# A change to a kernel

A Trainium2 kernel in raw Bass for eight cores. Each change is traced through the code before it is run; then its result is given, and at the end why.

## The inputs

From the reference program:

~~~python
D_MODEL = 1024
BATCH = 1
SEQ = 1024
DEPTH = 1
MEM_LEN = 256
HEAD_DIM = 64
POOL_WINDOWS = (2, 4, 8, 16)
POOL_GROUPS = len(POOL_WINDOWS)
POOL_WIDTH = D_MODEL // 4
POOL_CH = POOL_WIDTH // POOL_GROUPS
SB_WIDTH = D_MODEL // 2
SB_HEADS = SB_WIDTH // HEAD_DIM
MEM_HEADS = 4
MEM_WIDTH = D_MODEL // 4
MEM_HEAD_DIM = MEM_WIDTH // MEM_HEADS
MIX_WIDTH = POOL_WIDTH + SB_WIDTH + MEM_WIDTH
IN_SPLITS = (POOL_WIDTH, POOL_WIDTH, SB_WIDTH, SB_WIDTH, SB_WIDTH, SB_WIDTH, MEM_WIDTH, MEM_WIDTH)
IN_WIDTH = sum(IN_SPLITS)
Q_BLOCK = 128
EPS = 1e-6
DEPTH_2 = 2
N_A = DEPTH_2 // 2
N_B = DEPTH_2 - N_A
CONV_CH = D_MODEL
CONV_W = 3
N_HEADS = D_MODEL // HEAD_DIM
N_KV_HEADS = 4
GROUP = N_HEADS // N_KV_HEADS
WINDOW = 128
BLOCK = 128
ROT_DIM = HEAD_DIM // 4
ROPE_THETA = 500000.0
NEG_INF = -1e30
_drawn_inputs = setup_inputs
def setup_inputs(seed=0):
    out = dict(first_inputs(seed))
    for name, value in second_inputs(seed + 1).items():
        if name != "x":
            out[name + "_2"] = value
    return out
def setup_inputs(seed=0):
    import zlib
    import numpy as np
    out = dict(_drawn_inputs(seed))
    spreads = {}
    factors = {'norm_g': 3.92,
     'mem_norm_g': 8.0,
     'q_norm_g': 8.0,
     'k_norm_g': 8.0,
     'ln_a_2': 2.787,
     'ln_kv_2': 8.0,
     'k_norm_2': 8.0,
     'ln_b_2': 8.0,
     'q_norm_2': 8.0,
     'sinks_2': 64.0}
    for name, (base, spread) in spreads.items():
        noise = np.random.default_rng([zlib.crc32(name.encode()), seed]).standard_normal(out[name].shape)
        drawn = base * np.exp(spread * noise) if base else spread * noise
        out[name] = __import__('jax').numpy.asarray(drawn.astype(out[name].dtype))
    for name, factor in factors.items():
        out[name] = (out[name] * factor).astype(out[name].dtype)
    return out
~~~

## The kernel

This version passes the check below. Parts that the changes do not touch are left out, as marked.

~~~python
import numpy as np
import concourse.bass as bass
from concourse import mybir
from contextlib import ExitStack
F32 = mybir.dt.float32
F32R = mybir.dt.float32r
U32 = mybir.dt.uint32
ACT = mybir.ActivationFunctionType
ALU = mybir.AluOpType
AX = mybir.AxisListType.X
CORES = 8
P = 128
D = 1024
KC = D // P
S = 1024
# ... lines 16 to 19 left out
W = BAND + CONV_HALO
# ... lines 21 to 40 left out
B_PG = (24, 25)
B_MG = (26, 27)
B_OUT1 = 28
B_CONV = 36
B_OUT2 = 68
B_K2 = 76
B_V2 = 78
B_Q2 = 80
B_Z2 = 88
B_OUT3 = 96
NBLK = 104
EARLY = 4
LATE = 6
LAST = (6, 7, 4, 5, 0, 1, 2, 3)
FIRST = LATE + 2
STAGE1 = (B_K[1], B_Q[1], B_K[2], B_Q[2], B_K[3], B_Q[3]) + B_MQ + B_SG[0:2] + tuple(range(B_MEM, B_MEM + 4)) \
    + B_SG[2:4] + B_PV + B_PG + B_MG
OUT_SLOTS = (2, 3, 0, 1, 4, 5)
IN_ORDER = B_V + (B_K[0], B_Q[0]) + STAGE1 + tuple(range(B_OUT1, NBLK))
assert sorted(IN_ORDER) == list(range(NBLK))
def slot_of(b):
    if b in B_V:
        return B_V.index(b)
    if b in (B_K[0], B_Q[0]):
        return FIRST + b
    if b in STAGE1:
        return STAGE1.index(b) % EARLY
    return OUT_SLOTS[(b - B_OUT1) % LATE] if b < B_Q2 else LAST[(b - B_Q2) % len(LAST)]
SLOT = [slot_of(b) for b in range(NBLK)]
SLOT_TURN, SLOT_LAST = [0] * NBLK, [None] * NBLK
for _n, _b in enumerate(IN_ORDER):
    _same = [a for a in IN_ORDER[:_n] if SLOT[a] == SLOT[_b]]
    SLOT_TURN[_b] = 1 + sum(a not in B_V for a in _same)
    SLOT_LAST[_b] = _same[-1] if _same else None
TOKEN_BANKS = (0, 1, 2, 3, 4, 5)
USES = [(f"v{j}", b) for j, b in enumerate(TOKEN_BANKS)]
USES += [("vtok", 6), ("v6", 7), ("v7", 6), ("xnorm0", 0), ("xnorm1", 1), ("k00", 2), ("k01", 3), ("q0", 4)]
_ring = ["k10", "k11", "q1", "k20", "k21", "h0a", "h0b", "q2", "k30", "k31", "q3", "mq0", "mq1", "sg0", "sg1", "h1a",
         "h1b", "qs0", "qs1", "mnorm", "mk0", "mk1", "mv0", "mv1", "ht0", "ht1", "sg2", "mvturn", "mksum", "sg3", "pv0",
         "ha", "pv1", "pg0", "S0", "S1", "S2", "S3", "pg1", "S4", "S5", "mg0", "mg1", "T0", "T1", "A0", "T2", "A1", "T3",
         "pm0", "A2", "T4", "pm1", "T5", "A3", "A4", "A5"]
# ... lines 82 to 88 stand in the diff
         ("bq1", 0), ("bq2", 4), ("bq3", 6), ("qr0", 7), ("bz0", 0), ("s0", 1), ("sb0", 2),
         ("bz1", 7), ("qr1", 4), ("bz2", 0), ("s1", 5), ("sb1", 6), ("t0", 3), ("tb0", 4), ("s2", 1), ("sb2", 2),
         ("bz3", 0), ("a0", 7), ("t1", 3), ("tb1", 4), ("s3", 5), ("sb3", 6), ("a1", 7), ("t2", 3), ("tb2", 4),
         ("f0", 2), ("f1", 5), ("f2", 6), ("a2", 7), ("zt0", 0), ("zt1", 1), ("t3", 3), ("tb3", 4), ("a3", 7),
         ("f3", 3)]
BANK = dict(USES)
Z_BANK, TURN_BANK, VALUE_BANK = 4, 6, 7
BLOCK_USE = dict(enumerate(("mk0", "mk1", "mv0", "mv1"), B_MEM))
for _p in range(PAIRS):
    BLOCK_USE.update({B_K[_p]: f"k{_p}1", B_Q[_p]: f"q{_p}", B_V[_p]: "v7", B_SG[_p]: f"sg{_p}"})
for _c in range(2):
    BLOCK_USE.update({B_MQ[_c]: f"mq{_c}", B_PV[_c]: f"pv{_c}", B_PG[_c]: f"pg{_c}", B_MG[_c]: f"mg{_c}",
                      B_K2 + _c: f"bk{_c}", B_V2 + _c: f"bv{_c}"})
for _c in range(KC):
    BLOCK_USE.update({B_OUT1 + _c: f"o{_c}", B_OUT2 + _c: f"p{_c}"})
    BLOCK_USE.update({B_CONV + 4 * _c + _m: f"c{_c}{_m}" for _m in range(4)})
    BLOCK_USE.update({_b + _c: f"{_n}{_c // 2}" for _b, _n in ((B_Q2, "bq"), (B_Z2, "bz"), (B_OUT3, "f"))})
assert sorted(BLOCK_USE) == list(range(NBLK))
assert len(BANK) == len(USES)
TURN = {n: sum(BANK[m] == BANK[n] for m in list(BANK)[:i + 1]) for i, n in enumerate(BANK)}
C_ID, C_BLK, C_PERM, C_ONES, C_LATE, C_ZERO, C_END = 0, 128, 256, 384, 512, 640, 768
V_G1, V_GM, V_GA, V_GKV, V_GB, V_CONV, V_PS, V_QG, V_KG, V_QG2, V_KG2, V_SINK, V_EPS, V_END = (
    0, 8, 16, 24, 32, 40, 64, 66, 67, 68, 69, 70, 86, 88)
X_MIX_HI, X_MIX_LO, X_H1_HI, X_H1_LO, X_Y = 0, W, 0, W, 2 * W
MIX_ORDER = (2, 3, 4, 0, 1, 6, 5, 7)
GATE_ORDER = (2, 3, 4, 5, 0, 1, 6, 7)
VECTOR_LOWS = (B_OUT1 + 1, B_OUT1 + 2) + tuple(b for b in range(B_K2 + 1, NBLK, 2) if b != B_Q2 + 3)
SCALE_AFTER = (B_Z2 + 4, B_OUT3, B_OUT3 + 1, B_OUT3 + 2)
VECTOR_STEPS = (
    "late_ready halo_key acc_done mk_raw mq_norm0 mv_raw mq_norm1 mv_stack mq_stack0 mq_stack1 mk_norm "
    "k2_raw k2_norm v2_raw k2_rot "
    "win_ready k2_stack q2_sum0 q2_rot0 q2_sum1 q2_stack0 v2_stack q2_rot1 q2_stack1").split()
SCALAR_STEPS = (
    "mq_sq0 mq_sq1 mq_r m_r mk_sq mq_hi0 mq_hi1 mv_hi mk_r mk_hi "
    "r_own k2_sq k2_r k2_hi q2_sq0 q2_r0 v2_hi q2_sq1 q2_hi0 q2_r1 q2_hi1 "
    "z2_raw z2_act").split()
def unit(u):
    return u // 4, u // 2 % 2, u % 2
def own_queries(u):
    return slice(CONV_HALO, W - OWN) if unit(u)[1] else slice(W - OWN, W)
def first_col(u):
# ... lines 130 to 137 left out
def build(nc, xT, memT, wall, poolw, consts, vecs, gainq, cnt, win, rope, ropeq, out):
    ctx = ExitStack()
    with ctx:
# ... lines 141 to 143 left out
        xh, xl = at("xh", 0, [KC, S], F32R), at("xl", 32, [KC, S], F32R)
# ... lines 145 to 160 left out
        xs = at("xs", 96, [KC, W], F32)
        rbc, cst = at("rbc", 128, [S], F32), at("cst", 132, [C_END], F32)
        later, never = at("later", 135, [P], F32R), at("never", 135.5, [P], F32R)
        vec = at("vec", 136, [V_END], F32)
# ... lines 165 to 185 left out
        mx, mh, ml = xw[:, :, 0:M], xh[:, :, 0:M], xl[:, :, 0:M]
# ... lines 187 to 190 left out
        qs = [xl[:, c, 0:2 * W].rearrange("p (h t) -> p h t", h=2) for c in range(2)]
        mt = [xw[:, 2 + n, 0:2 * M].rearrange("p (a b) -> p a b", a=2) for n in range(4)]
        mt += [at(f"mt{n}", 176.25 + 2 * (n - 4), [2, M], F32)[:, :, :] for n in (4, 5)]
        mph = [xl[:, a, 0:HALF].rearrange("p (a b) -> p a b", a=4) for a in (6, 2)]
        mpl = [xl[:, a, 0:HALF].rearrange("p (a b) -> p a b", a=4) for a in (7, 3)]
# ... lines 196 to 202 left out
        sqx, ssx = at("sqx", D0 + 21.5, [W], F32), at("ssx", D0 + 22.5625, [W], F32)
# ... lines 204 to 225 left out
        q2s = xl[:, :, 512:768].rearrange("p c (h t) -> p c h t", h=2)
        ps = ctx.enter_context(nc.psum_tensor("ps", [P, 8, HALF], F32))
# ... lines 228 to 231 left out
        eps = vec[:, V_EPS:V_EPS + 1]
        sems = {}
        def sig(name):
            if name not in sems:
                sems[name] = ctx.enter_context(nc.semaphore(name))
            return sems[name]
# ... lines 238 to 247 left out
        def wait(eng, name, v):
            if v > 0:
                eng.wait_ge(sig(name), v)
        def ready(eng, use):
            eng.wait_ge(sig(f"bank_ready{BANK[use]}"), TURN[use])
        def freed(ins, use):
            ins.then_inc(sig(f"bank_free{BANK[use]}"), 1)
        def bank(use, cols=slice(0, HALF), rows=slice(None)):
            return ps[rows, BANK[use], cols]
        def chain_of(eng, name):
            n = [0]
            def link(ins):
                n[0] += 1
                ins.then_inc(sig(name), 1)
                eng.wait_ge(sig(name), n[0])
# ... lines 263 to 270 left out
        def emptied(eng, use):
            eng.wait_ge(sig(f"bank_free{BANK[use]}"), TURN[use])
        @block.sync
        def _(sy):
# ... lines 275 to 289 left out
            sy.dma_start(vec[:, :], vecs).then_inc(sig("vec_in"), 16)
# ... lines 291 to 320 left out
            sy.dma_start(xs[:, :, :], xT[:, :, T0:]).then_inc(sig("xs_in"), 16)
# ... lines 322 to 341 left out
        def _(pool):
# ... lines 343 to 348 left out
            def memory_square(k):
# ... lines 350 to 352 left out
                else:
                    pool.wait_ge(sig("msq_used"), k)
                    ins = pool.tensor_tensor(msum, msum, msq[:, k % 2, :], ALU.add)
# ... lines 356 to 390 left out
            def window_add(dst, src, off, lag, rows=slice(None)):
                link(pool.tensor_tensor(dst[rows, off + lag:], src[rows, off + lag:], src[rows, off:WU - lag], ALU.add))
# ... lines 393 to 396 left out
            def pooling(c):
                low, top = rows_of(0), rows_of(1)
                emptied(pool, f"pv{c}")
# ... lines 400 to 412 left out
                pool.sem_inc(sig("pooled"), 1)
# ... lines 414 to 517 left out
        def _(sc):
            link = chain_of(sc, "act_chain")
            def copy_hi(b):
                weight_hi(sc, lambda o, i: sc.activation(o, i, ACT.Copy), b)
            def norm(dst, src, scale, done):
                link(sc.activation(dst, src, ACT.Ln, bias=eps, scale=scale))
                sc.activation(dst, dst, ACT.Exp, scale=-0.5).then_inc(sig(done), 1)
            def betas(u):
                c0 = first_col(u)
                sc.wait_ge(sig("z_ready"), u + 1)
                for h in range(2):
                    z = ps[:, Z_BANK + h, c0:]
                    sc.activation(mq[:, u % 2, h, c0:HALF], z, ACT.Sigmoid, scale=-0.125)
                    sc.activation(z, z, ACT.Sigmoid, scale=0.125).then_inc(sig("beta_ready"), 1)
            def weights_hi(u, h):
                c0 = first_col(u)
                sc.wait_ge(sig("a_turned"), 2 * u + h + 1)
                wait(sc, "av_done", 2 * (u - 1) + h + 1)
                sc.activation(split_a[h][:, c0 // P:, 0, :], ps[:, TURN_BANK, c0:].rearrange("p (b q) -> p b q", q=P),
                              ACT.Copy).then_inc(sig("a_hi"), 1)
            def output_low(n):
                sc.wait_ge(sig("av_done"), 4 * (n + 1))
                wait(sc, "y_done", n)
                sc.activation(ylow[0:64, :, :], ps[64:128, VALUE_BANK, :].rearrange("d (h s q) -> d h s q", h=2, s=2)[:, :, 0],
                              ACT.Copy).then_inc(sig("y_low"), 1)
            def halo_betas(g, part):
# ... lines 544 to 548 left out
                sc.activation(h_m[rows, keys], z, ACT.Sigmoid, scale=-0.125)
                freed(sc.activation(h_a[rows, keys], z, ACT.Sigmoid, scale=0.125), use)
# ... lines 551 to 554 left out
            def halo_hi():
                for use, first, count in (("ht0", 0, 4), ("ht1", 4, 2)):
                    ready(sc, use)
                    src, dst = halo_view(use, first, count)
                    sc.activation(dst(0), src, ACT.Copy).then_inc(sig("halo_a_hi"), 1)
            def halo_low():
                ready(sc, "ha")
                src = bank("ha", slice(0, 32), rows_of(1)).rearrange("d (n s t) -> d n s t", s=2, t=2)[:, :, 0]
                sc.activation(h_low[0:64, :, :, :].rearrange("d p h t -> d (p h) t"), src, ACT.Copy)\
                    .then_inc(sig("halo_low"), 1)
            def halo_mixed_hi():
                sc.wait_ge(sig("halo_mixed"), 1)
                sc.activation(xh[:, 2:2 + PAIRS, X_MIX_HI:X_MIX_HI + CONV_HALO], h_mix[:, :, :], ACT.Copy)\
                    .then_inc(sig("halo_hi"), 1)
            def gate_act(n):
                use = ("sg0", "sg1", "sg2", "sg3", "pg0", "pg1", "mg0", "mg1")[n]
                emptied(sc, use)
                wait(sc, "gate_done", n - 1)
                sc.activation(gate_buffer[n % 2][:, :], ybuf[:, GATE_ORDER[n], :], ACT.Sigmoid)\
                    .then_inc(sig("gate_act"), 1)
            def memory_split(k):
# ... lines 576 to 579 left out
                sc.activation(msq[:, k % 2, :], mx[:, k, :], ACT.Square).then_inc(sig("msq_ready"), 1)
                sc.activation(mh[:, k, :], mx[:, k, :], ACT.Copy, scale=vec[:, V_GM + k:V_GM + k + 1])\
                    .then_inc(sig("mh_hi"), 1)
            def memory_query_square(c):
                emptied(sc, f"mq{c}")
                sc.activation(mqr[:, c, :], ybuf[:, 6 + c, :], ACT.Square).then_inc(*mark(f"mq_sq{c}"))
            def memory_norms():
                emptied(sc, "qs0")
                emptied(sc, "qs1")
                emptied(sc, "mnorm")
                link(sc.activation(mqr, mqr, ACT.Ln, bias=eps, scale=1.0 / 64))
                link(sc.activation(mr, mr, ACT.Ln, bias=eps, scale=1.0 / D))
                sc.activation(mqr, mqr, ACT.Exp, scale=-0.5).then_inc(*mark("mq_r"))
                sc.activation(mr, mr, ACT.Exp, scale=-0.5).then_inc(*mark("m_r"))
            def memory_key_square():
                sc.wait_ge(*marked("mk_raw"))
                sc.activation(mkr, km, ACT.Square).then_inc(*mark("mk_sq"))
            def memory_query_hi(c):
                sc.wait_ge(*marked(f"mq_norm{c}"))
                for h in range(2):
                    own = rows_of(h)
                    ins = sc.activation(qs[c][own, h, :], ybuf[own, 6 + c, :], ACT.Copy)
                ins.then_inc(*mark(f"mq_hi{c}"))
            def memory_key_norm():
                emptied(sc, "mksum")
                link(sc.activation(mkr, mkr, ACT.Ln, bias=eps, scale=1.0 / 64))
                sc.activation(mkr, mkr, ACT.Exp, scale=-0.5).then_inc(*mark("mk_r"))
            def memory_keys_hi():
                sc.wait_ge(*marked("mk_norm"))
                for h in range(2):
                    own, oth = rows_of(h), rows_of(1 - h)
                    sc.activation(mkh[own, :, h, :], km[own, :, :], ACT.Copy)
                    ins = sc.activation(mkh[oth, :, h, :], km[own, :, :], ACT.Copy)
                ins.then_inc(*mark("mk_hi"))
            def memory_values_hi():
                ready(sc, "mvturn")
                sc.activation(mvs[:, :, :, 0:64].rearrange("p m h d -> p (m h) d"),
                              bank("mvturn").rearrange("p (a d) -> p a d", d=64), ACT.Copy).then_inc(*mark("mv_hi"))
# ... lines 618 to 623 left out
            def memory_probs_hi(g):
# ... lines 625 to 627 left out
                sc.activation(mph[g % 2].rearrange("p a b -> p (a b)"), bank(f"T{g}"), ACT.Copy)\
                    .then_inc(sig("mp_hi"), 1)
            def memory_low(g):
                ready(sc, f"A{g}")
                wait(sc, "my_done", g)
                sc.activation(mylow[0:64].rearrange("p a b -> p (a b)"), bank(f"A{g}", slice(0, 2 * P), rows_of(1)),
                              ACT.Copy).then_inc(sig("my_low"), 1)
            def mixed_hi(n):
# ... lines 636 to 639 left out
                if c < 2:
                    emptied(sc, f"pm{c}")
# ... lines 642 to 645 left out
                sc.activation(xh[:, c, X_MIX_HI + a:X_MIX_HI + W], ybuf[:, c, a:], ACT.Copy).then_inc(sig("mix_hi"), 1)
            def value_weights_hi(q):
                ks = slice(2 * q, 2 * q + 2)
                sc.wait_ge(sig(f"v_in{q}"), 16 * PAIRS)
                sc.activation(values[0][:, :, ks, :], values[2][:, :, ks, :], ACT.Copy).then_inc(sig("wv_hi"), 1)
            def tokens_hi(k):
                sc.wait_ge(sig(f"x_in{k}"), 16)
                sc.activation(xh[:, k, :], xin[:, k, :], ACT.Copy, scale=vec[:, V_G1 + k:V_G1 + k + 1])\
                    .then_inc(sig("xh_hi"), 1)
            def tokens_square(k):
                if k >= 3:
                    sc.wait_ge(sig("sq_used"), k - 2)
                sc.activation(acc[:, :] if k == 0 else xsq[k % 2][:, :], xin[:, k, :], ACT.Square)\
                    .then_inc(sig("sq_ready"), 1)
            def values_hi(j):
                ready(sc, f"v{j}")
                sc.activation(vst[:, :, j, 0:64], bank(f"v{j}").rearrange("p (n d) -> p n d", d=64),
                              ACT.Copy, scale=rtok[:, j, 0:1]).then_inc(sig("v_hi"), 1)
            def token_norm(a):
                cols = slice(HALF * a, HALF * a + HALF)
                ready(sc, f"xnorm{a}")
                freed(sc.activation(rbc[:, cols], bank(f"xnorm{a}"), ACT.Ln, bias=eps, scale=1.0 / D), f"xnorm{a}")
                emptied(sc, f"xnorm{a}")
                sc.activation(rbc[:, cols], rbc[:, cols], ACT.Exp, scale=-0.5).then_inc(sig("r_ready"), 1)
# ... lines 670 to 682 left out
            freed(sc.activation(flat_r, bank("vtok", slice(0, 2 * BLOCKS)), ACT.Ln, bias=eps, scale=1.0 / D), "vtok")
            emptied(sc, "vtok")
            sc.activation(flat_r, flat_r, ACT.Exp, scale=-0.5).then_inc(sig("rtok_ready"), 1)
# ... lines 686 to 782 left out
                if (u, at) == (14, 1):
                    for g in range(2, MGROUPS):
                        memory_exp(g)
                    gate_act(5)
                if (u, at) == (14, 2):
                    memory_probs_hi(0)
                    copy_hi(B_OUT1)
                    copy_hi(B_OUT1 + 4)
                if (u, at) == (15, 0):
                    memory_probs_hi(1)
                    gate_act(6)
                if (u, at) == (15, 1):
                    memory_low(0)
                    memory_probs_hi(2)
                    copy_hi(B_OUT1 + 1)
                if (u, at) == (15, 2):
                    memory_low(1)
                    memory_probs_hi(3)
                    gate_act(7)
                    copy_hi(B_OUT1 + 2)
            for u in range(UNITS):
                if u and u % 2 == 0:
                    output_low(u // 2 - 1)
                beside(u, 0)
                weights_hi(u, 0)
                if u + 1 < UNITS:
                    betas(u + 1)
                beside(u, 1)
                weights_hi(u, 1)
                beside(u, 2)
            output_low(UNITS // 2 - 1)
            memory_low(2)
            mixed_hi(3)
            copy_hi(B_OUT1 + 3)
            memory_probs_hi(4)
            mixed_hi(4)
            memory_low(3)
            memory_probs_hi(5)
            mixed_hi(5)
            mixed_hi(6)
            memory_low(4)
# ... lines 824 to 837 stand in the diff
            freed(ins, "rnorm1")
            for c in range(KC):
                for m in range(4):
                    copy_hi(B_CONV + 4 * c + m + 4)
                sc.wait_ge(sig("cz_raw"), c + 1)
                sc.activation(zr[:, c % 2, :], zr[:, c % 2, :], ACT.Silu).then_inc(sig("cz_act"), 1)
                sc.wait_ge(sig("cy_ready"), c + 1)
                sc.activation(xh[:, c, X_Y:X_Y + BAND], cy[:, c % 2], ACT.Copy).then_inc(sig("cy_hi"), 1)
            sc.preload_act_table_set("natural_log_exp_and_others")
            for c in range(KC):
                copy_hi(B_OUT2 + c + 4)
                sc.wait_ge(sig("x2_done"), c + 1)
                sc.activation(xh[:, c, 0:BAND], xs[:, c, CONV_HALO:], ACT.Copy,
                              scale=vec[:, V_GKV + c:V_GKV + c + 1]).then_inc(sig("h2_hi"), 1)
                wait(sc, "sq2_used", c)
                sc.activation(sqx[:, 0:BAND], xs[:, c, CONV_HALO:], ACT.Square).then_inc(sig("sq2_ready"), 1)
                sc.activation(xl[:, c, 0:OWN], xs[:, c, W - OWN:], ACT.Copy,
                              scale=vec[:, V_GB + c:V_GB + c + 1]).then_inc(sig("h3_hi"), 1)
            copy_hi(B_Q2)
            copy_hi(B_Q2 + 1)
            ready(sc, "rnorm2")
            link(sc.activation(rbc[:, 0:BAND], bank("rnorm2", slice(0, BAND)), ACT.Ln, bias=eps, scale=1.0 / D))
            freed(sc.activation(rbc[:, 0:BAND], rbc[:, 0:BAND], ACT.Exp, scale=-0.5), "rnorm2")
            ready(sc, "rtok")
            freed(sc.activation(rown[:, :], bank("rtok", slice(0, 1)), ACT.Ln, bias=eps, scale=1.0 / D), "rtok")
            sc.wait_ge(sig(f"bank_free{BANK['rtok']}"), TURN["rtok"])
            sc.activation(rown[:, :], rown[:, :], ACT.Exp, scale=-0.5).then_inc(*mark("r_own"))
            sc.wait_ge(*marked("r_own"))
            def flat(t):
                return t.rearrange("p a b -> p (a b)")
            def own_read(dst, use):
                ready(sc, use)
                freed(sc.activation(dst, bank(use, slice(0, 2 * P)), ACT.Copy, scale=rown[:, 0:1]), use)
                sc.wait_ge(sig(f"bank_free{BANK[use]}"), TURN[use])
            def queries(n):
                return flat(qt[:, KC * n:KC * n + KC, :])
            def query_read(n, m):
                own_read(queries(n)[:, 2 * P * m:2 * P * m + 2 * P], f"bq{2 * n + m}")
            def query_square(n):
                if n:
                    sc.wait_ge(*marked("q2_sum0"))
                sc.activation(flat(qsq[:, :, :]), queries(n), ACT.Square).then_inc(*mark(f"q2_sq{n}"))
            def query_norm(n):
                r = qnorm[:, KC * n:KC * n + KC]
                sc.wait_ge(*marked(f"q2_sum{n}"))
                link(sc.activation(r, r, ACT.Ln, bias=eps, scale=1.0 / 64))
                sc.activation(r, r, ACT.Exp, scale=-0.5).then_inc(*mark(f"q2_r{n}"))
            def query_hi(n):
                cs = slice(4 * n, 4 * n + 4)
                ready(sc, f"qr{n}")
                for h in range(2):
                    ins = sc.activation(q2s[rows_of(h), cs, h, :],
                                        bank(f"qr{n}", rows=rows_of(h)).rearrange("p (c t) -> p c t", c=4), ACT.Copy)
                ins.then_inc(*mark(f"q2_hi{n}"))
            def gate_read(n):
                own_read(zg[:, 2 * P * n:2 * P * n + 2 * P], f"bz{n}")
                if n == 3:
                    sc.sem_inc(*mark("z2_raw"))
            sc.wait_ge(*marked("k2_raw"))
            sc.activation(flat(kt[:, :, :]), flat(k2[:, :, :]), ACT.Square).then_inc(*mark("k2_sq"))
            copy_hi(B_Q2 + 2)
            ready(sc, "kn")
            link(sc.activation(flat(kt[:, :, :]), bank("kn"), ACT.Ln, bias=eps, scale=1.0 / 64))
            sc.activation(flat(kt[:, :, :]), flat(kt[:, :, :]), ACT.Exp, scale=-0.5).then_inc(*mark("k2_r"))
# ... lines 902 to 904 left out
            for h in range(2):
                own, oth = rows_of(h), rows_of(1 - h)
                for to in (own, oth):
                    for c in range(2):
                        ins = sc.activation(kdh[to, 2 * c + h, :], k2[own, c, :], ACT.Copy)
# ... lines 910 to 918 left out
            sc.activation(vs2[:, :, :, 0:64].rearrange("p g b d -> p b g d"),
                          bank("vturn").rearrange("p (b g d) -> p b g d", b=2, g=4), ACT.Copy).then_inc(*mark("v2_hi"))
# ... lines 921 to 928 left out
            def sink_exp(g):
# ... lines 930 to 933 left out
                for q in range(4):
# ... lines 935 to 938 left out
                    if q % 2:
                        freed(ins, use)
                sc.activation(sm[:, g % 2, 2, :], sm[:, g % 2, 2, :], ACT.Exp).then_inc(sig("s_exp"), 1)
            def band_hi(g):
                for n in range(2):
# ... lines 944 to 947 left out
                    sc.activation(p2h[:, n, :], bank(use), ACT.Copy).then_inc(sig("p2_hi"), 1)
            def band_low(g):
                ready(sc, f"a{g}")
                wait(sc, "y2_done", g)
                sc.activation(y2t[0:64, :], bank(f"a{g}", rows=rows_of(1)), ACT.Copy).then_inc(sig("y2_low"), 1)
            def output_hi(g):
                sc.wait_ge(sig("y2_gated"), g + 1)
                cs = slice(2 * g, 2 * g + 2)
                sc.activation(xl[:, cs, 256:384], y2[:, cs, :], ACT.Copy).then_inc(sig("y2_hi"), 1)
# ... lines 957 to 992 left out
        def _(ve):
# ... lines 994 to 1001 left out
            def scaled(dst, use, r, width, col=0):
                ready(ve, use)
                ins = ve.tensor_tensor(dst, bank(use, slice(col, col + width)), r, ALU.mult)
                freed(ins, use)
                return ins
            def is_in(use):
                ve.wait_ge(sig(f"bank_free{BANK[use]}"), TURN[use])
# ... lines 1009 to 1020 left out
            def key_weights(u):
                c0 = first_col(u)
                for h in range(2):
                    wait(ve, "a_turned", 2 * (u - 1) + h + 1)
# ... lines 1025 to 1031 left out
            def output_sum(n):
# ... lines 1033 to 1036 left out
                wait(ve, "y_mixed", p - 1)
                link(ve.tensor_tensor(ylow[0:64, :, :], y[:, :, 1], ylow[0:64, :, :], ALU.add))
                for h in range(2):
                    ins = ve.tensor_tensor(ysb[p % 2][rows_of(h), cols], y[:, h, 0], ylow[0:64, h, :], ALU.add)
# ... lines 1041 to 1046 left out
            def query_read(p):
# ... lines 1048 to 1051 left out
                is_in(f"q{p}")
# ... lines 1053 to 1058 left out
            def read(dst, use, width):
                ready(ve, use)
                freed(ve.tensor_copy(dst, bank(use, slice(0, width))), use)
            def halo_weights():
                for use in ("h0a", "h0b", "h1a", "h1b"):
                    is_in(use)
# ... lines 1065 to 1067 left out
            def halo_lo():
                for n, (use, first, count) in enumerate((("ht0", 0, 4), ("ht1", 4, 2))):
# ... lines 1070 to 1073 left out
                    freed(ve.tensor_tensor(part[0], t.rearrange("p b (g e) -> p b g e", g=2)[:, :, :, 0:8], part[1],
                                           ALU.subtract), use)
            def halo_sum():
# ... lines 1077 to 1079 left out
                link(ve.tensor_tensor(low.rearrange("d p h t -> d (p h) t"),
                                      bank("ha", slice(0, 32), rows_of(0)).rearrange("d (n s t) -> d n s t", s=2, t=2)[:, :, 1],
                                      low.rearrange("d p h t -> d (p h) t"), ALU.add))
                for h in range(2):
                    ins = ve.tensor_tensor(h_y[rows_of(h), :, :], y[:, :, h, 0], low[:, :, h, :], ALU.add)
                freed(ins, "ha")
                is_in("ha")
                ve.sem_inc(sig("halo_y"), 1)
            def memory_lo(k):
                ve.wait_ge(sig("mh_hi"), k + 1)
                ve.scalar_tensor_tensor(ml[:, k, :], mx[:, k, :], vec[:, V_GM + k:V_GM + k + 1], xh.bitcast(F32)[:, k, 0:M],
                                        ALU.mult, ALU.subtract).then_inc(sig("mh_lo"), 1)
            def memory_key_read(c):
                ve.wait_ge(*marked("m_r"))
                scaled(km[:, c, :], f"mk{c}", mr, M)
                if c:
                    is_in("mk0")
                    is_in("mk1")
                    ve.sem_inc(*mark("mk_raw"))
            def memory_value_read(c):
                scaled(vm[:, c, :], f"mv{c}", mr, M)
                if c:
                    is_in("mv0")
                    is_in("mv1")
                    ve.sem_inc(*mark("mv_raw"))
            def memory_query_norm(c):
                ve.wait_ge(*marked("mq_r"))
                link(ve.scalar_tensor_tensor(ybuf[:, 6 + c, :], ybuf[:, 6 + c, :], vec[:, V_QG:V_QG + 1],
                                             mqr[:, c, :], ALU.mult, ALU.mult))
                ve.sem_inc(*mark(f"mq_norm{c}"))
            def memory_query_lo(c):
                ve.wait_ge(*marked(f"mq_hi{c}"))
                for h in range(2):
                    own, oth = rows_of(h), rows_of(1 - h)
                    ins = ve.tensor_tensor(qs[c][oth, h, :], ybuf[own, 6 + c, :], xl.bitcast(F32)[own, c, W * h:W * h + W],
                                           ALU.subtract)
                ins.then_inc(*mark(f"mq_stack{c}"))
            def memory_key_norm():
                ve.wait_ge(*marked("mk_r"))
                ve.scalar_tensor_tensor(km, km, vec[:, V_KG:V_KG + 1], mkr, ALU.mult, ALU.mult).then_inc(*mark("mk_norm"))
            def memory_values_lo():
# ... lines 1121 to 1125 left out
                freed(ins, "mvturn")
                is_in("mvturn")
                ve.sem_inc(*mark("mv_stack"))
# ... lines 1129 to 1136 left out
            def pool_out(c):
                ready(ve, f"pm{c}")
                ve.wait_ge(sig("gate_done"), 5 + c)
                ins = ve.scalar_tensor_tensor(ybuf[:, c, :], bank(f"pm{c}", slice(0, W)), vec[:, V_PS + c:V_PS + c + 1],
                                              ybuf[:, c, :], ALU.mult, ALU.mult)
                freed(ins, f"pm{c}")
            def memory_max(g):
# ... lines 1144 to 1146 left out
                is_in(f"S{g}")
# ... lines 1148 to 1151 left out
            def memory_probs_lo(g):
                ve.wait_ge(sig("mp_hi"), g + 1)
                a = (6, 2)[g % 2]
                ins = ve.tensor_tensor(mpl[g % 2].rearrange("p a b -> p (a b)"), bank(f"T{g}"), xl.bitcast(F32)[:, a, 0:HALF],
                                       ALU.subtract)
                freed(ins, f"T{g}")
            def memory_out(g):
# ... lines 1159 to 1162 left out
                for h in range(2):
                    ins = ve.tensor_tensor(mqn[rows_of(h), c, cols], bank(f"A{g}", slice(P * h, P * h + n), rows_of(0)),
                                           mylow[0:64, h, 0:n], ALU.add)
                freed(ins, f"A{g}")
                is_in(f"A{g}")
                ve.sem_inc(sig("my_done"), 1)
# ... lines 1169 to 1173 left out
            def tokens_lo(k):
                ve.wait_ge(sig("xh_hi"), k + 1)
                ve.scalar_tensor_tensor(xl[:, k, :], xin[:, k, :], vec[:, V_G1 + k:V_G1 + k + 1], xh.bitcast(F32)[:, k, :],
                                        ALU.mult, ALU.subtract).then_inc(sig("xh_lo"), 1)
            def tokens_sum(k):
# ... lines 1179 to 1181 left out
                ve.tensor_tensor(acc[:, :], acc[:, :], xsq[k % 2][:, :], ALU.add).then_inc(sig("sq_used"), 1)
            def values_lo(j):
                ve.wait_ge(sig("v_hi"), j + 1)
                freed(ve.scalar_tensor_tensor(vst[:, :, j, 64:128],
# ... lines 1186 to 1207 left out
            link(ve.tensor_scalar(vec[:, V_QG:V_QG + 1], vec[:, V_QG:V_QG + 1], 0.125, None, ALU.mult))
            link(ve.tensor_scalar(vec[:, V_QG2:V_QG2 + 1], vec[:, V_QG2:V_QG2 + 1], 0.125, None, ALU.mult))
            ve.sem_inc(*mark("acc_done"))
# ... lines 1211 to 1309 left out
                        memory_den(g)
                if (u, at) == (14, 2):
                    gate_read("mg0", 6)
                if (u, at) == (14, 3):
                    for g in range(2, MGROUPS):
                        memory_den(g)
                    memory_probs_lo(0)
                if (u, at) == (15, 0):
                    gate_read("mg1", 7)
                if (u, at) == (15, 1):
                    memory_probs_lo(1)
                if (u, at) == (15, 2):
                    memory_out(0)
                    memory_probs_lo(2)
                    weight_lo(B_OUT1 + 1)
                if (u, at) == (15, 3):
                    memory_out(1)
                    pool_out(0)
                    memory_probs_lo(3)
            def pool_read(c):
                scaled(pu[:, c, :], f"pv{c}", rbc[:, U0:], WU)
            for u in range(UNITS):
                beside(u, 0)
                weights_low(u, 0)
                if u and u % 2 == 0:
                    output_sum(u // 2 - 1)
                beside(u, 1)
                if u + 1 < UNITS:
                    products(u + 1)
                beside(u, 2)
                weights_low(u, 1)
                if u + 1 < UNITS:
                    key_weights(u + 1)
                beside(u, 3)
            output_sum(UNITS // 2 - 1)
            memory_out(2)
            pool_out(1)
            weight_lo(B_OUT1 + 2)
            memory_probs_lo(4)
            memory_out(3)
            memory_probs_lo(5)
# ... lines 1351 to 1370 stand in the diff
            for c in range(KC):
                w = [vec[:, V_CONV + 3 * c + t:V_CONV + 3 * c + t + 1] for t in range(3)]
                v, y = cv[:, c % 2, :], cy[:, c % 2]
                scaled(cr[:, :], f"c{c}0", rw2, W)
                is_in(f"c{c}0")
                scaled(v, f"c{c}1", cr[:, :], W)
                is_in(f"c{c}1")
                if c >= 2:
                    ve.wait_ge(sig("cy_lo"), c - 1)
                link(ve.tensor_scalar(y, v[:, 0:BAND], w[0], None, ALU.mult))
                link(ve.scalar_tensor_tensor(y, v[:, 1:BAND + 1], w[1], y, ALU.mult, ALU.add))
                link(ve.scalar_tensor_tensor(y, v[:, 2:BAND + 2], w[2], y, ALU.mult, ALU.add))
                scaled(br[:, c % 2, :], f"c{c}2", rb, BAND)
                is_in(f"c{c}2")
                link(ve.tensor_tensor(y, y, br[:, c % 2, :], ALU.mult))
                scaled(zr[:, c % 2, :], f"c{c}3", rb, BAND)
                is_in(f"c{c}3")
                ve.sem_inc(sig("cz_raw"), 1)
                ve.wait_ge(sig("cz_act"), c + 1)
                link(ve.tensor_tensor(y, y, zr[:, c % 2, :], ALU.mult))
                ve.sem_inc(sig("cy_ready"), 1)
                ve.wait_ge(sig("cy_hi"), c + 1)
                ve.tensor_tensor(xl[:, c, X_Y:X_Y + BAND], y, xh.bitcast(F32)[:, c, X_Y:X_Y + BAND], ALU.subtract)\
                    .then_inc(sig("cy_lo"), 1)
# ... lines 1395 to 1400 stand in the diff
                ve.sem_inc(sig("x2_done"), 1)
                ve.wait_ge(sig("h2_hi"), c + 1)
                ve.scalar_tensor_tensor(xh[:, c, 256:256 + BAND], xs[:, c, CONV_HALO:], vec[:, V_GKV + c:V_GKV + c + 1],
                                        xh.bitcast(F32)[:, c, 0:BAND], ALU.mult, ALU.subtract).then_inc(sig("h2_lo"), 1)
                ve.wait_ge(sig("sq2_ready"), c + 1)
                wait(ve, "sq2_used", c)
                ve.tensor_tensor(ssx[:, 0:BAND], ssx[:, 0:BAND], sqx[:, 0:BAND], ALU.add).then_inc(sig("sq2_used"), 1)
                ve.wait_ge(sig("h3_hi"), c + 1)
                ve.scalar_tensor_tensor(xl[:, c, 128:256], xs[:, c, W - OWN:], vec[:, V_GB + c:V_GB + c + 1],
                                        xl.bitcast(F32)[:, c, 0:OWN], ALU.mult, ALU.subtract).then_inc(sig("h3_lo"), 1)
                if c in (5, 7):
                    weight_lo(B_K2 + 1 if c == 5 else B_V2 + 1)
            link(ve.tensor_scalar(nsink[:, :], vec[:, V_SINK:V_SINK + 16], -1.0, None, ALU.mult))
            weight_lo(B_Q2 + 1)
            is_in("rnorm2")
            rband = rbc[:, 0:BAND]
            for c in range(2):
                scaled(k2[:, c, :], f"bk{c}", rband, BAND)
            is_in("bk0")
            is_in("bk1")
            ve.sem_inc(*mark("k2_raw"))
            ve.wait_ge(sig("rope_in"), 16)
            ve.wait_ge(sig("win_in"), 16)
            ve.wait_ge(sig("qtab_in"), 32)
            link(ve.tensor_scalar(qtab[:, 2 * ROT:], qtab[:, 2 * ROT:], 0.125, None, ALU.mult))
            ve.wait_ge(*marked("k2_r"))
            ins = ve.scalar_tensor_tensor(k2[:, :, :], k2[:, :, :], vec[:, V_KG2:V_KG2 + 1], kt[:, :, :],
                                          ALU.mult, ALU.mult)
            freed(ins, "kn")
            is_in("kn")
            ve.sem_inc(*mark("k2_norm"))
            for c in range(2):
                scaled(v2[:, c, :], f"bv{c}", rband, BAND)
            is_in("bv0")
            is_in("bv1")
            ve.sem_inc(*mark("v2_raw"))
            ready(ve, "kt")
            ins = ve.tensor_tensor(kt[:, :, :], bank("kt").rearrange("p (a b) -> p a b", b=BAND),
                                   rt[:, 1, :].unsqueeze(1).broadcast_to((P, 2, BAND)), ALU.mult)
            freed(ins, "kt")
            link(ve.tensor_tensor(k2[:, :, :], k2[:, :, :], rt[:, 0, :].unsqueeze(1).broadcast_to((P, 2, BAND)),
                                  ALU.mult))
            is_in("kt")
            link(ve.tensor_tensor(k2[:, :, :], k2[:, :, :], kt[:, :, :], ALU.add))
            ve.sem_inc(*mark("k2_rot"))
            ve.tensor_copy(identr, ident)
            ve.tensor_copy(wnr, wn[:, :]).then_inc(*mark("win_ready"))
            def query_sum(n):
                ve.wait_ge(*marked(f"q2_sq{n}"))
                ve.tensor_reduce(qnorm[:, KC * n:KC * n + KC], qsq[:, :, :], AX, ALU.add).then_inc(*mark(f"q2_sum{n}"))
            def query_rotate(n):
# ... lines 1452 to 1462 left out
                link(ve.tensor_tensor(q[:, :, 0:ROT], q[:, :, 0:ROT], qrot[:, :, :], ALU.add))
                ve.sem_inc(*mark(f"q2_rot{n}"))
            q2f = xl.bitcast(F32)[:, :, 512:768].rearrange("p c (h t) -> p c h t", h=2)
            def query_lo(n):
# ... lines 1467 to 1473 left out
                freed(ins, use)
                is_in(use)
                ve.sem_inc(*mark(f"q2_stack{n}"))
# ... lines 1477 to 1497 left out
            freed(ins, "vturn")
            is_in("vturn")
            ve.sem_inc(*mark("v2_stack"))
# ... lines 1501 to 1510 left out
            def sink_sum(g):
                m = sm[:, g % 2]
                ve.wait_ge(sig("s_exp"), g + 1)
                link(ve.tensor_tensor(m[:, 1, :], m[:, 1, :], m[:, 2, :], ALU.add))
                ve.reciprocal(m[:, 3, :], m[:, 1, :]).then_inc(sig("s_den"), 1)
            def band_lo(g):
                for n in range(2):
# ... lines 1518 to 1520 left out
                    freed(ins, use)
                is_in(f"t{g}")
                is_in(f"tb{g}")
                ve.sem_inc(sig("p2_lo"), 1)
            def band_out(g):
                ve.wait_ge(sig("y2_low"), g + 1)
                for h in range(2):
                    a = bank(f"a{g}", rows=rows_of(0)).rearrange("d (c h t) -> d h c t", c=2, h=2)[:, h]
                    b = y2t[0:64, :].rearrange("d (c h t) -> d h c t", c=2, h=2)[:, h]
                    ins = ve.tensor_tensor(y2[rows_of(h), 2 * g:2 * g + 2, :], a, b, ALU.add)
                freed(ins, f"a{g}")
                is_in(f"a{g}")
                ve.sem_inc(sig("y2_done"), 1)
# ... lines 1534 to 1541 left out
            def output_lo(g):
                cs = slice(2 * g, 2 * g + 2)
                ve.wait_ge(sig("y2_hi"), g + 1)
                ve.tensor_tensor(xl[:, cs, 384:512], y2[:, cs, :], xl.bitcast(F32)[:, cs, 256:384], ALU.subtract)\
# ... lines 1546 to 1585 left out
        def _(pe):
# ... lines 1587 to 1607 left out
            def window(a, z):
                return (lambda k: xh[:, k, a:z]), (lambda k: xl[:, k, a:z])
# ... lines 1610 to 1612 left out
            def scores(u):
# ... lines 1614 to 1616 left out
                if u % 4 == 0:
                    for use in (f"k{p}0", f"k{p}1", f"q{p}"):
                        emptied(pe, use)
                if u == 0:
                    pe.wait_ge(*marked("late_ready"))
                    emptied(pe, "v5")
                wait(pe, "a_ready", 2 * u)
# ... lines 1624 to 1633 left out
            def turn(u, h):
                c0 = first_col(u)
                pe.wait_ge(sig("a_ready"), 2 * u + h + 1)
                if u + h == 0:
                    emptied(pe, "v7")
                wait(pe, "a_split", 2 * u + h)
# ... lines 1640 to 1642 left out
            def attend(u, h):
                p, q, half = unit(u)
                pe.wait_ge(sig("a_split"), 2 * u + h + 1)
                if half + h == 0:
                    if u == 0:
                        emptied(pe, "v6")
                        for j in range(BLOCKS):
                            emptied(pe, f"v{j}")
                    wait(pe, "y_done", u // 2)
# ... lines 1652 to 1656 left out
            def halo_scores(g, part):
# ... lines 1658 to 1661 left out
                if part == "a":
                    emptied(pe, f"k{2 * g + 1}0")
                    emptied(pe, f"k{2 * g + 1}1")
# ... lines 1665 to 1680 left out
            def halo_values(first, last):
                if first == 0:
                    emptied(pe, "ht0")
                    emptied(pe, "ht1")
# ... lines 1685 to 1732 left out
            def memory_values(g):
                c = g // MQBLOCKS
                emptied(pe, f"T{g}")
# ... lines 1736 to 1891 left out
            def value_steps(j, use, part, k, start=False, stop=False):
                x, w = ((xh, 0), (xl, 0), (xh, 1))[part]
# ... lines 1894 to 1917 left out
            for a in range(2):
                both(f"xnorm{a}", ones, acc[:, HALF * a:HALF * a + HALF], HALF)
            keys(0, 0)
            keys(0, 1)
            own(B_Q[0], "q0")
            keys(1, 0, 0, 2)
            scores(0)
            keys(1, 0, 2)
            keys(1, 1, 0, 2)
            for u in range(UNITS):
                turn(u, 0)
                if u + 1 < UNITS:
                    scores(u + 1)
                beside(u, 1)
                turn(u, 1)
                beside(u, 2)
                attend(u, 0)
                beside(u, 3)
                attend(u, 1)
            early = 3
            pe.wait_ge(sig("halo_lo"), 1)
            emptied_z = 2 * UNITS
            pe.wait_ge(sig("a_ready"), emptied_z)
            out1(0, 0, early)
            pool_mix(1)
            memory_turn(5)
            memory_values(3)
            out1(1, 0, early)
            memory_values(4)
            pe.wait_ge(sig("a_split"), 2 * UNITS)
            out1(2, 0, early)
            memory_values(5)
            pe.wait_ge(sig("y_done"), 2 * PAIRS)
            out1(3, 0, early)
            for c in range(4):
                out1(c, early, KC)
            for c in range(4, KC):
                out1(c)
            for c in range(KC):
                for m in range(4):
                    off = CONV_HALO * (m // 2)
                    b, use = B_CONV + 4 * c + m, f"c{c}{m}"
# ... lines 1960 to 1966 stand in the diff
                        chunks=("cy_lo", 0) if c == 0 else None)
            def band_block(n, use):
                project(B_K2 + n, use, *parts(xh, 0, 256, BAND), chunks=("h2_lo", 0) if n == 0 else None)
            def own_pair(b, use, hi, lo, first=0, last=KC, chunks=None):
                s, adds = SLOT[b], use[0] == "f"
                for k in range(first, last):
                    if k == 0:
                        pe.wait_ge(sig(f"w_lo{s}"), SLOT_TURN[b])
                        pe.wait_ge(sig(f"w_lo{s + 1}"), SLOT_TURN[b + 1])
                        if not adds:
                            open_bank(use)
                    if chunks:
                        pe.wait_ge(sig(chunks), k // 2 + 1)
                    dst = bank(use, slice(0, 2 * P))
                    pe.matmul(dst, xl[:, k, hi:hi + OWN], pairs[s][0][:, :, k, :], start=(k == 0 and not adds), stop=False,
                              skip_group_check=adds)
                    pe.matmul(dst, xl[:, k, hi:hi + OWN], pairs[s][1][:, :, k, :], start=False, stop=False,
                              skip_group_check=adds)
                    ins = pe.matmul(dst, xl[:, k, lo:lo + OWN], pairs[s][0][:, :, k, :], start=False, stop=(k == KC - 1),
                                    skip_group_check=adds)
                if last == KC:
                    filled(ins, use)
            band_block(0, "bk0")
            band_block(1, "bk1")
            pe.wait_ge(sig("sq2_used"), KC)
            both("rnorm2", ones, ssx[:, 0:BAND], BAND)
            both("rtok", ssx[:, BAND - OWN:BAND], ones[:, 0:2], 2)
            band_block(2, "bv0")
            pe.wait_ge(*marked("k2_sq"))
            both("kn", blkones, kt[:, :, :].rearrange("p a b -> p (a b)"), HALF)
            band_block(3, "bv1")
            pe.wait_ge(*marked("k2_norm"))
            both("kt", perm, k2[:, :, :].rearrange("p a b -> p (a b)"), HALF)
            pe.wait_ge(sig("h3_lo"), KC)
            own_pair(B_Q2, "bq0", 0, OWN)
            pe.wait_ge(*marked("v2_raw"))
            open_bank("vturn")
            for m in range(2):
                for d in range(2):
                    a = P * (2 * m + d)
                    ins = pe.transpose(bank("vturn", slice(a, a + P)), v2[:, d, P * m:P * m + P], ident)
            filled(ins, "vturn")
# ... lines 2009 to 2057 left out
            def residual(n):
                open_bank(f"f{n}")
                for d in range(2):
                    pe.matmul(bank(f"f{n}", slice(P * d, P * d + P)), xs[:, 2 * n + d, W - OWN:], ident, start=(d == 0),
# ... lines 2062 to 2157 left out
    for core in range(CORES):
# ... lines 2159 to 2169 left out
~~~

## The check

Each version is built for the chip and then run in the instruction-level simulator with its race detector on. The run must end, and the outputs must be finite and agree with the reference within bounds. A version can fail by a data race, a semaphore race, a deadlock, NaN or inf, wrong values, a read of memory that it has not written, or a refusal by the build. The simulator fills memory that was never written with NaN and refuses most reads of bytes that still belong to an earlier tile. The race detector takes semaphore waits and drains, with what follows from them, as order. Queue order serves between TensorE's matmuls and transposes, except in the row-tile case below; on another engine it does not order a compute instruction's write after an earlier compute instruction's read, whatever the distance. It also counts as data races, when nothing orders them, two engines on one PSUM bank and 32-partition quadrant, reads included; two matmuls from different row tiles of one tiling mode into one bank and quadrant; and two Pool instructions in which different Q7 cores both read or both write the same 16 partitions, the cores being counted from each operand's start partition. A wait on an engine's compute instruction covers its earlier compute instructions. Most reads of SBUF or PSUM bytes last written under another tensor's name are refused, padding included.

## Change 1, to the kernel above

~~~diff
--- before.py
+++ after.py
@@ -82,7 +82,7 @@
 USES += [(n, i % 4) for i, n in enumerate(_ring)]
 USES += [(f"o{c}", (4 + c) % 8) for c in range(KC)] + [("rnorm1", 2)]
 SUM_BANK = 2
-CONV_BANKS = (3, 4, 5, 6, 7, 0, 1)
+CONV_BANKS = (4, 5, 6, 7, 0, 1, 3)
 USES += [(f"c{c}{m}", CONV_BANKS[(4 * c + m) % len(CONV_BANKS)]) for c in range(KC) for m in range(4)]
 USES += [(f"p{c}", (3 + c) % 8) for c in range(KC)] + [("rnorm2", 1)]
 USES += [("bk0", 3), ("bk1", 4), ("rtok", 2), ("bv0", 5), ("kn", 3), ("bv1", 6), ("kt", 1), ("bq0", 7), ("vturn", 5),
@@ -824,14 +824,21 @@
             memory_low(5)
             copy_hi(B_OUT1 + 5)
             mixed_hi(7)
+            def square(c):
+                sc.wait_ge(sig("h1_lo"), c + 1)
+                x1 = bank(f"o{c}", slice(0, W))
+                sc.activation(x1, x1, ACT.Square).then_inc(sig("sq1_ready"), 1)
             for c in range(KC):
+                x1 = bank(f"o{c}", slice(0, W))
                 sc.wait_ge(sig("x1_done"), c + 1)
-                sc.activation(xl[:, c, X_H1_HI:X_H1_HI + W], xs[:, c, :], ACT.Copy,
+                sc.activation(xl[:, c, X_H1_HI:X_H1_HI + W], x1, ACT.Copy,
                               scale=vec[:, V_GA + c:V_GA + c + 1]).then_inc(sig("h1_hi"), 1)
-                wait(sc, "sq1_used", c)
-                sc.activation(sqx[:, :], xs[:, c, :], ACT.Square).then_inc(sig("sq1_ready"), 1)
+                if c:
+                    square(c - 1)
+                sc.activation(xs[:, c, :], x1, ACT.Copy).then_inc(sig("x1_kept"), 1)
                 if c + LATE < KC + 4:
                     copy_hi(B_OUT1 + c + LATE)
+            square(KC - 1)
             ready(sc, "rnorm1")
             link(sc.activation(rbc[:, 0:W], bank("rnorm1", slice(0, W)), ACT.Ln, bias=eps, scale=1.0 / D))
             ins = sc.activation(rbc[:, 0:W], rbc[:, 0:W], ACT.Exp, scale=-0.5)
@@ -1351,20 +1358,26 @@
             memory_out(4)
             memory_out(5)
             ve.wait_ge(sig("xs_in"), 16)
-            link(ve.memset(ssx[:, :], 0.0))
+            def square_sum(c):
+                ve.wait_ge(sig("sq1_ready"), c + 1)
+                square = bank(f"o{c}", slice(0, W))
+                if c == 0:
+                    ins = ve.tensor_copy(ssx[:, :], square)
+                else:
+                    is_in(f"o{c - 1}")
+                    ins = ve.tensor_tensor(ssx[:, :], ssx[:, :], square, ALU.add)
+                freed(ins, f"o{c}")
             for c in range(KC):
+                x1 = bank(f"o{c}", slice(0, W))
                 ready(ve, f"o{c}")
-                ins = ve.tensor_tensor(xs[:, c, :], bank(f"o{c}", slice(0, W)), xs[:, c, :], ALU.add)
-                freed(ins, f"o{c}")
-                is_in(f"o{c}")
-                ve.sem_inc(sig("x1_done"), 1)
+                ve.tensor_tensor(x1, x1, xs[:, c, :], ALU.add).then_inc(sig("x1_done"), 1)
                 ve.wait_ge(sig("h1_hi"), c + 1)
-                ve.scalar_tensor_tensor(xl[:, c, X_H1_LO:X_H1_LO + W], xs[:, c, :], vec[:, V_GA + c:V_GA + c + 1],
+                ve.scalar_tensor_tensor(xl[:, c, X_H1_LO:X_H1_LO + W], x1, vec[:, V_GA + c:V_GA + c + 1],
                                         xl.bitcast(F32)[:, c, X_H1_HI:X_H1_HI + W], ALU.mult, ALU.subtract)\
                     .then_inc(sig("h1_lo"), 1)
-                ve.wait_ge(sig("sq1_ready"), c + 1)
-                wait(ve, "sq1_used", c)
-                ve.tensor_tensor(ssx[:, :], ssx[:, :], sqx[:, :], ALU.add).then_inc(sig("sq1_used"), 1)
+                if c:
+                    square_sum(c - 1)
+            square_sum(KC - 1)
             is_in("rnorm1")
             rw2, rb = ur[:, :], rbc[:, CONV_HALO:W]
             link(ve.tensor_tensor(rw2, rbc[:, 0:W], rbc[:, 0:W], ALU.mult))
@@ -1395,6 +1408,7 @@
             link(ve.memset(ssx[:, :], 0.0))
             for c in range(KC):
                 ready(ve, f"p{c}")
+                ve.wait_ge(sig("x1_kept"), c + 1)
                 ins = ve.tensor_tensor(xs[:, c, CONV_HALO:], bank(f"p{c}", slice(0, BAND)), xs[:, c, CONV_HALO:], ALU.add)
                 freed(ins, f"p{c}")
                 is_in(f"p{c}")
@@ -1960,7 +1974,7 @@
                     project(b, use, *parts(xl, X_H1_HI + off, X_H1_LO + off, W - off),
                             chunks=("h1_lo", 0) if c == 0 and m == 0 else None)
                     if c == 0 and m == 1:
-                        pe.wait_ge(sig("sq1_used"), KC)
+                        emptied(pe, f"o{KC - 1}")
                         both("rnorm1", ones, ssx[:, :], W)
             for c in range(KC):
                 project(B_OUT2 + c, f"p{c}", lambda k: xh[:, k, X_Y:X_Y + BAND], lambda k: xl[:, k, X_Y:X_Y + BAND],
~~~

### Trace

1. Hunks in order.
 - Hunk 1: `CONV_BANKS` is rotated from (3,4,5,6,7,0,1) to (4,5,6,7,0,1,3). This moves the banks and `TURN` values of the `c{c}{m}` uses.
 - Hunk 2 (ScalarE): `x1` is now `bank(f"o{c}", slice(0, W))` in PSUM. The high copy reads it, `square(c-1)` squares it in place, and a new Copy moves it to `xs[:, c, :]` with increment `x1_kept`. `sqx` and `sq1_used` disappear from this loop.
 - Hunk 3 (VectorE): the sum of bank and `xs` is written back into the bank, the low part reads the bank, and `square_sum` accumulates the squares into `ssx` and frees the bank.
 - Hunk 4 (VectorE): a wait on `x1_kept` before `xs` is updated in the second residual.
 - Hunk 5 (TensorE): the wait before `rnorm1` becomes `emptied(pe, "o7")`.

2. Bank numbers. `o{c}` sits in (4+c)%8: o0=4, o1=5, o2=6, o3=7, o4=0, o5=1, o6=2, o7=3. `rnorm1` is in 2. With the new rotation c00=4, c01=5, c02=6, c03=7, c10=0, c11=1, c12=3, c13=4. Why move bank 3? o7 is freed last, so the first conv blocks now take the banks freed first, and bank 3 is needed only at c12. `TURN` is recomputed from `USES`, and the number of uses is unchanged.

3. Can the waits close a cycle? Trip c=0: VectorE adds and raises `x1_done` to 1; ScalarE raises `h1_hi` to 1, copies to `xs`, runs `copy_hi(B_OUT1 + 6)`. VectorE raises `h1_lo` to 1. Trip c=1: VectorE raises `x1_done` to 2; ScalarE raises `h1_hi` to 2, then `square(0)` needs `h1_lo` 1, already there, and `sq1_ready` becomes 1. VectorE raises `h1_lo` to 2, and `square_sum(0)` needs `sq1_ready` 1, which ScalarE gives without waiting for any later VectorE step. Trip c=7 repeats this with 8, 7, 7. After the loops `square(7)` needs `h1_lo` 8 and `square_sum(7)` needs `sq1_ready` 8. On the printed lines no wait points backwards.

4. TensorE side. c00 opens bank 4 once o0 is free, which happens in VectorE's trip c=1; c01 opens bank 5, freed in trip 2. After c01 comes `emptied(pe, "o7")`, met by `square_sum(7)`. The sum reading `ssx` is then complete, because the increment is attached to that add, and earlier VectorE instructions are covered. `rnorm1` goes to bank 2, freed by `square_sum(6)`. This closes.

5. Operand legality. The add `x1, x1, xs[:, c, :]` has one PSUM tensor and one SBUF tensor and a float32 PSUM output. The low part takes `x1` from PSUM and `xl.bitcast(F32)` from SBUF. `square_sum` takes `ssx` from SBUF and the bank. The Trainium skill's PSUM page allows a VectorE instruction at most one PSUM tensor input, and none of these has two. ScalarE may read and write PSUM in float32. No refusal arises here.

6. The removed `memset` of `ssx`: who writes `ssx` first? In `square_sum(0)`, `ve.tensor_copy(ssx[:, :], square)` covers all W columns. `square_sum(1)` begins with `is_in("o0")`, which waits for that copy. Each later sum waits for the previous one. Nothing unwritten is read.

7. Bytes of `xs`. VectorE's add reads `xs[:, c, :]` and carries the `x1_done` increment; ScalarE writes the same columns only after `wait_ge(sig("x1_done"), c + 1)`. The later reader waits on `x1_kept`. The `xs` bytes are ordered.

8. In-place square against the low part. `square(c)` waits for `h1_lo` at c+1, so VectorE's read of bank o{c} is over before ScalarE overwrites it. Is ScalarE's own Copy to `xs` over before the square replaces the bank? Issue order on ScalarE does not by itself show the Copy complete before the square. The lines between are, for c=0, `copy_hi(B_OUT1 + 6)`, then the wait on `x1_done` 2 and the Copy of trip 1; neither wait visibly covers the kept Copy. No wait on `x1_kept` precedes `square` on ScalarE. By the check's rule queue order does not order a write after an earlier read on this engine, so this write-after-read is a second suspicion, unless a left-out line of `copy_hi` covers it.

9. The bank itself, between engines, trip c=0. ScalarE, after `x1_done` 1: the high Copy reads bank 4 and raises `h1_hi` to 1. There is no square at c=0, so the next instruction is `sc.activation(xs[:, c, :], x1, ACT.Copy)`, which reads bank 4 again. VectorE, released by `ve.wait_ge(sig("h1_hi"), c + 1)`, runs `ve.scalar_tensor_tensor(xl[...], x1, ...)`, which also reads bank 4. Does anything order the two reads? The kept Copy waits for nothing after `x1_done` 1. VectorE waits on `h1_hi`, an increment attached to the instruction before the kept Copy, so it does not cover it. `x1_kept` is awaited only in the second residual loop. The reads are unordered, on all 128 partitions.

10. Middle trip c=4, bank 0. Before the kept Copy ScalarE runs `square(3)`, which waits for `h1_lo` at 4. That is the low part of trip 3; the low part of trip 4 raises `h1_lo` to 5. So the kept Copy of o4 and VectorE's low part on o4 are again free to overlap. Trip 7, bank 3: `square(6)` waits for `h1_lo` 7, while the low part concerned gives 8. Every trip has the same hole.

11. Does reading alone count? The PSUM page of the Trainium skill says that two engines on one bank and quadrant collide, with ScalarE-read against VectorE-read included, and the hardware does not arbitrate. The check counts it as a data race, reads included. In the old code the high Copy and the square read `xs` in SBUF, so this pairing is new.

12. `square(c-1)` on bank o{c-1} beside VectorE's low part on bank o{c}: different banks, so no clash. `square_sum(c-1)` waits for the square by `sq1_ready`, and its bank is otherwise idle then.

13. Weighing. Waits, turns, operand rules and first writes hold. The unordered pair of reads in bank 4 at c=0 exists on every schedule, since no semaphore path joins the kept Copy and the low part. It is met before the possible write-after-read of step 8 and is of the same class. The forecast is a data race, a PSUM bank conflict between ScalarE and VectorE on bank o0.

Verdict before the run: it fails with a data race (chance of passing: 4 in 100).

### Result

The version failed with a data race.

~~~text
PsumBankConflict: PSUM bank conflict (core 0): DVE READ(ps) and the earlier Activation READ(ps) both use PSUM bank 4, partitions 0-31, and nothing orders them: the earlier instruction is Activation instruction #256 and engine DVE is only synchronized with Activation instructions through #255.
Prior Instruction I-1198 : ACT Activation out=[dt.float32@xs_63_set:[[2064, 128], [1, 258]]] in=[dt.float32@ps_set+2048:[[4096, 128], [1, 258]], 0, 1, 0] func=ActivationFunctionType.Copy  update:S[x1_kept]++1
Current Instruction I-2178 : DVE TensorScalarPtr wait:S[h1_hi]>=1 out=[dt.float32r@xl_50_set+258:[[8192, 128], [1, 258]]] in=[dt.float32@ps_set+2048:[[4096, 128], [1, 258]], dt.float32@vec_68_set+16:[[88, 128], [1, 1]], dt.float32@xl_50_set:[[8192, 128], [1, 258]]] op0=AluOpType.mult reverse0=False op1=AluOpType.subtract reverse1=False apply_transpose=False is_tensor_scalar_addr=False is_scalar_tensor_tensor=True is_tensor_tensor_scan=False negate_second_output=False  update:S[h1_lo]++1
~~~

## Trying a fix

Step 9 found this. Activation #256 is the kept Copy of o0 out of bank 4; VectorE's low part, released by `h1_hi` 1, is ordered only through #255, the high Copy. A wait on `x1_kept` before every low part supplies the missing order, and covers step 8 too.

~~~diff
--- before.py
+++ after.py
@@ -1373,4 +1373,5 @@
                 ve.tensor_tensor(x1, x1, xs[:, c, :], ALU.add).then_inc(sig("x1_done"), 1)
                 ve.wait_ge(sig("h1_hi"), c + 1)
+                ve.wait_ge(sig("x1_kept"), c + 1)
                 ve.scalar_tensor_tensor(xl[:, c, X_H1_LO:X_H1_LO + W], x1, vec[:, V_GA + c:V_GA + c + 1],
                                         xl.bitcast(F32)[:, c, X_H1_HI:X_H1_HI + W], ALU.mult, ALU.subtract)\
~~~

The low part of trip c now follows the kept Copy. `square(c)` waits for that low part through `h1_lo`, so the in-place write follows the Copy's read as well. No cycle arises: before the kept Copy stands only `square(c - 1)`, which needs `h1_lo` at c, raised one trip earlier. The counts of `x1_kept` reach 8 as before. The remaining risk is a fault in left-out lines or in the rotated banks. Chance of passing: 86 in 100.

The patched version passed the check.

The run confirms that waiting on `x1_kept` cures the fault, in the simulator only; the patched version was not run on a chip. The order between the low part and the kept Copy is the one that was missing. From trip 1 on the wait also puts the low part after `square(c - 1)`, which works on another bank; only that part is more order than needed. The forecast's "before the kept Copy stands only `square(c - 1)`" is false: the `x1_done` wait and the high Copy stand there too. No other printed place needs mending.

## Why change 1 failed

The rule comes from the check: two engines reading one PSUM bank and quadrant need order, and a wait on an engine's compute instruction covers it and its earlier compute instructions, none later.

A chip would be at risk as well (not run). The Trainium skill's PSUM page measured ScalarE-read with VectorE-read on one bank and quadrant raising `PSUM_COLLISION`, with mostly wrong data for the readers, where the streams overlap; here the reads can overlap. The original kernel was protected because those ScalarE reads took `xs` in SBUF.

The trace in hindsight. The forecast before the run was right. Step 9 decided it, with the very pair and bank of the message; step 10 holds for the later trips, and step 11 supplied the rule for two reads. Step 8's write-after-read, the kept Copy against `square(c)` in place, is not settled by the message, and for trips 0 to 5 it rests partly on lines left out: `copy_hi` itself is printed, but the body of `weight_hi`, which it calls, is not. In trips 6 and 7 no `copy_hi` runs, and no printed wait between the kept Copy and `square(c)` covers that Copy, so there the printed lines alone leave the write unordered by the check's rule. Step 6 has a slip that changes nothing: `square_sum(1)` begins with the wait on `sq1_ready`, and `is_in("o0")` follows it. The patched version does not have it: `square(c)` waits for `h1_lo` at c+1, whose instruction comes after the wait on `x1_kept` at c+1.

To carry over. When operands move from SBUF into PSUM, check that any two accesses by different engines to one bank and quadrant, reads included, are ordered one way or the other. A wait on an earlier instruction does not order the later ones of that engine.
